# A change to a kernel

A Trainium2 kernel in raw Bass. Each change is traced through the code before it is run; then its result is given, and at the end why.

## The inputs

From the reference program:

~~~python
D_MODEL = 1024
BATCH = 1
SEQ = 128
DEPTH = 2
DEC_BATCH = 1
DEC_SEQ = 1024
PAST_LEN = 128
GRID_W = 64
N_MIXERS = 3
N_SC = len(range(0, DEPTH, N_MIXERS))
N_MLA = len(range(1, DEPTH, N_MIXERS))
N_HY = len(range(2, DEPTH, N_MIXERS))
D_FF = 4 * D_MODEL
MOD_CHUNKS = 6
EPS = 1e-6
N_HEADS = 16
QK_NOPE = 64
ROPE_DIM = 32
AXIS_ROPE = ROPE_DIM // 2
QK_DIM = QK_NOPE + ROPE_DIM
V_DIM = 64
Q_RANK = 384
KV_RANK = 256
ROPE_THETA = 10000.0
Q_BLOCK = 128
HY_EMB = 33
HY_BANDS = (HY_EMB - 1) // 2
HY_ORDER = 64
HY_TARGET = 1e-2
HY_FAST = 0.3
HY_SLOW = 1.5
kernel_name = 'hybrid_conv_mla_hyena_diffusion_step'
F32 = jnp.float32
~~~

The reference program's inputs, by name, type and shape:

~~~text
x_prompt: float32 [1, 128, 1024]
x_sample: float32 [1, 1024, 1024]
cache_ckv: float32 [1, 1, 128, 256]
cache_kpe: float32 [1, 1, 128, 32]
c: float32 [1, 1024]
c_ctx: float32 [1024]
norm1_g: float32 [2, 1024]
norm2_g: float32 [2, 1024]
mod_w: float32 [2, 1024, 6144]
mod_b: float32 [2, 6144]
mlp_w1: float32 [2, 1024, 4096]
mlp_w2: float32 [2, 4096, 1024]
sc_w_in: float32 [1, 1024, 3072]
sc_conv_w: float32 [1, 3, 1024]
sc_conv_b: float32 [1, 1024]
sc_w_out: float32 [1, 1024, 1024]
mla_w_dq: float32 [1, 1024, 384]
mla_q_norm_g: float32 [1, 384]
mla_w_uq: float32 [1, 384, 1536]
mla_w_dkv: float32 [1, 1024, 288]
mla_kv_norm_g: float32 [1, 256]
mla_w_ukv: float32 [1, 256, 2048]
mla_qn_g: float32 [1, 96]
mla_kn_g: float32 [1, 96]
mla_w_o: float32 [1, 1024, 1024]
hy_w_in: float32 [0, 1024, 3072]
hy_conv_w: float32 [0, 3, 3072]
hy_conv_b: float32 [0, 3072]
hy_f_w0: float32 [0, 33, 64]
hy_f_b0: float32 [0, 64]
hy_f_w1: float32 [0, 64, 64]
hy_f_b1: float32 [0, 64]
hy_f_w2: float32 [0, 64, 64]
hy_f_b2: float32 [0, 64]
hy_f_w3: float32 [0, 64, 2048]
hy_sin_freq: float32 [0, 64]
hy_bias: float32 [0, 1024]
hy_w_out: float32 [0, 1024, 1024]
~~~

## The kernel

This version passes the check below. Parts that the changes do not touch are left out, as marked.

~~~python
from contextlib import ExitStack
import concourse.bass as bass
from concourse import mybir
from concourse.alu_op_type import AluOpType as ALU
ACT = mybir.ActivationFunctionType
AX_X = mybir.AxisListType.X
F32 = mybir.dt.float32
F32R = mybir.dt.float32r
ds = bass.ds
P = 128
D = 1024
KT = D // P
NS, NP = 1024, 128
N = NS + NP
NT = N // P
TB = 384
BANK = 512
# ... lines 18 to 24 left out
HEADS, NOPE, ROPE, QK, VD = 16, 64, 32, 96, 64
QR, KVR = 384, 256
QT, CT = QR // P, KVR // P
KEYS = N + 128
KTILES = KEYS // P
PROMPT_K, CACHE_K = 8, 9
PAIRS = HEADS // 2
# ... lines 32 to 34 left out
WSLOT = 1024
LAYERS = 2
STEPS = 19
STEP = [(k, q * 512, 512, q) for q in range(2) for k in (0, 1, 2, 3, 4, 5, 6, 7, CACHE_K)] + [(PROMPT_K, NS, NP, 2)]
PR = 3
LAG = 3
SPLIT_AT = 4
TURN_Q, TURN_K = STEPS - 2, STEPS
MAX_B, MAX_A = 1, TURN_K + 3
# ... lines 44 to 50 stand in the diff
BLOCKS_IN, BLOCKS_OUT, BLOCKS_CHUNK = 3 * KT, KT, 2 * HT
MLP_BLOCKS = CHUNKS * BLOCKS_CHUNK
B_IN = 0
B_OUT = B_IN + BLOCKS_IN
B_MLP0 = B_OUT + BLOCKS_OUT
B_LAT = B_MLP0 + MLP_BLOCKS
B_ATT = B_LAT + QT + CT + 1
# ... lines 58 to 62 left out
for _name, _rows in (("norm1_g", 2 * KT), ("norm2_g", 2 * KT), ("conv_w", 3 * KT), ("conv_b", KT),
                     ("c", KT), ("c_ctx", KT), ("q_norm_g", QT), ("kv_norm_g", CT), ("qn_col", 1), ("kn_col", 1)):
    VEC[_name] = (_row, _row + _rows)
    _row += _rows
# ... lines 67 to 73 stand in the diff
def block_stages(b):
    if B_ATT <= b < B_WO:
        return 0
    for start in (B_MLP0, B_MLP1):
        if start <= b < start + MLP_BLOCKS:
            return 1 if (b - start) % BLOCKS_CHUNK < HT else 2
    return 1
NORM_STAGES = {B_IN: 1, B_MLP0: 1, B_LAT: 1, B_LAT + QT + 1: 1, B_ATT: 1, B_MLP1: 1}
# ... lines 82 to 95 stand in the diff
    def enter(self, i, **step):
        self.i, self.step, self.entered = i, step, dict(self.at)
    def leave(self, turns):
        for k, n in self.step.items():
            assert self.at[k] - self.entered[k] == n, (k, self.at[k] - self.entered[k], n)
            self.at[k] = self.entered[k] + n * turns
        for k in self.at:
            assert k in self.step or self.at[k] == self.entered[k], k
        self.i, self.step = None, {}
    def count(self, key, back=0, f=lambda n: n):
        n = self.at[key] - back
        v = f(n)
        if self.i is None or not self.step.get(key):
            return v
        return self.i * (f(n + self.step[key]) - v) + v
def build(nc, T, outs):
    y_t, new_ckv, new_kpe = outs
    with ExitStack() as ctx:
# ... lines 114 to 118 left out
        def new(name, shape, dt=F32):
# ... lines 120 to 146 left out
        kpe_sq = new("kpe_sq", [P, KTILES])
# ... lines 148 to 151 left out
        w_hi = [new(f"w_hi{s}", [P, WSLOT], F32R) for s in range(2)]
        w_lo = [new(f"w_lo{s}", [P, WSLOT], F32R) for s in range(2)]
# ... lines 154 to 180 left out
        k_tok = new("k_tok", [P, KTILES, 2, QK])
        v_hi = new("v_hi", [P, KTILES, 3 * VD], F32R)
        v_lo = new("v_lo", [P, KTILES, 3 * VD], F32R)
# ... lines 184 to 193 left out
        ssq = new("ssq", [P, 2 * NT + 2 * KTILES])
# ... lines 195 to 197 left out
        ps = nc.alloc_psum_tensor("ps", [P, 8 * BANK], F32)
        def bank(k, n=BANK):
# ... lines 200 to 202 left out
        def mean_ps(s):
            b0 = (3 * (s % 2) + 2) * BANK + TB
# ... lines 205 to 210 left out
        mod_prod = ps[:, 6 * BANK:8 * BANK]
        shift_ps = ps[:, 6 * BANK:6 * BANK + 2 * KT]
        def cols3(tile):
# ... lines 214 to 219 stand in the diff
        w_loaded = [sem(f"w_loaded{s}") for s in range(2)]
        m_loaded = [sem(f"m_loaded{s}") for s in range(2)]
# ... lines 222 to 259 left out
        unit_done = sem("unit_done")
        unit_hi = sem("unit_hi")
        unit_sq = sem("unit_sq")
        pool_self = sem("pool_self")
        rotated = sem("rotated")
        unit_free = sem("unit_free")
        max_mm = sem("max_mm")
        max_free = sem("max_free")
        ssq_done = sem("ssq_done")
# ... lines 269 to 281 left out
        def _(sp):
            L = Place(b=0, m=FIRST_MODS)
            def load(index, words=WSLOT):
                s = L.at["b"] % 2
                src = wall[ds(index, 1), :, 0:words].rearrange("a p n -> p (a n)")
                sp.lower_ap_dma(src)
                if L.i is not None or L.at["b"] >= 2:
                    sp.wait_ge(w_lo_done, L.count("b", 1))
                sp.dma_start(w_raw[s][:, 0:words], src).then_inc(w_loaded[s], 16)
                L.at["b"] += 1
            def load_mod(index):
# ... lines 293 to 295 left out
                if L.i is not None or L.at["m"] >= FIRST_MODS + 2:
                    sp.wait_ge(mod_done, L.count("m", 1))
                sp.dma_start(mod_raw[s][:, :], src).then_inc(m_loaded[s], 16)
                L.at["m"] += 1
            sp.dma_start(vec[:, :], T["vecs"]).then_inc(vec_loaded, 16)
            sp.dma_start(ident[:, :], T["ident"]).then_inc(const_in, 16)
            sp.dma_start(mod_bias[:, :], T["mod_bias"]).then_inc(const_in, 16)
            def load_x(j):
                sp.dma_start(x[:, j, :], T["x_t"][:, j, :]).then_inc(x_loaded[j], 16)
            def load_shift(k):
                sp.dma_start(mod_shift[:, k, :], T["mod_cols"][k]).then_inc(shift_loaded[k], 16)
            def load_scale(k):
                sp.dma_start(mod_scale[:, k, :], T["scale_rows"][k]).then_inc(scale_loaded[k], 16)
# ... lines 309 to 328 left out
            sp.dma_start(kpe[:, CACHE_K, :], T["cache_kpe"][0, 0]).then_inc(gains_in, 16)
            sp.dma_start(g_q[:, :], T["mla_qn_g"].to_broadcast([P, QK])).then_inc(gains_in, 16)
            sp.dma_start(g_k[:, :], T["mla_kn_g"].to_broadcast([P, QK])).then_inc(gains_in, 16)
# ... lines 332 to 351 left out
            if LAYERS > 1:
                load(B_LAT)
                load(B_LAT + 1)
                sp.wait_ge(mod_done, 2 * MODS)
                sp.dma_start(trig[:, :, :, :], T["trig"]).then_inc(gains_in, 16)
                sp.wait_ge(stage_done, stages_through(B_LAT - 1))
# ... lines 358 to 368 stand in the diff
                sp.dma_start(x[:, :, :], x_dram).then_inc(x_back, 16)
                with sp.Fori(1, KT // 2) as i:
                    L.enter(i - 1, b=2)
# ... lines 372 to 375 left out
            for j in range(KT):
                sp.wait_ge(stage_free, STAGES - KT + j + 1)
                sp.dma_start(y_t[:, j, :], x[:, j, :]).then_inc(y_stored, 16)
            sp.wait_ge(y_stored, 16 * KT)
        @block.gpsimd
        def _(pool):
# ... lines 382 to 386 left out
            def split_lo(words=WSLOT):
                s = L.at["b"] % 2
                pool.wait_ge(w_hi_done, L.count("b", -1))
                pool.tensor_tensor(w_lo[s][:, 0:words], w_raw[s][:, 0:words], w_hi[s][:, 0:words].bitcast(F32),
                                   ALU.subtract).then_inc(w_lo_done, 1)
                L.at["b"] += 1
# ... lines 393 to 398 left out
            def p_low(head, j):
                n = NP if j == STEPS - 1 else BANK
                s = (head * STEPS + j) % PR
                pool.wait_ge(p_hi_done, A.count("j", -1))
# ... lines 403 to 410 stand in the diff
                    for s in range(2):
                        ins = pool.tensor_tensor(halves(rot_b[:, :, :])[:, :, :, s, :], halves(qr)[:, :, :, 1 - s, :],
                                                 halves(rot_sin[:, :, :])[:, :, :, s, :], ALU.mult)
                    ins.then_inc(pool_self, 1)
                    pool.wait_ge(pool_self, A.count("n", -1))
                    ins = pool.tensor_tensor(qr, rot_a[:, :, :], rot_b[:, :, :], ALU.add)
                    if h == 0:
                        ins.then_inc(pool_self, 1)
                        pool.wait_ge(pool_self, A.count("n", -2))
# ... lines 420 to 426 stand in the diff
            if LAYERS > 1:
                split_lo(block_words(B_ATT))
                split_lo(block_words(B_ATT + 1))
                pool.wait_ge(h_lo_done, 4 * KT + QT + CT)
                pool.wait_ge(x_spilled, 16)
                done = {}
                for part, value, signal in ((v_hi[:, :, VD:2 * VD], 1.0, p_free), (v_lo[:, :, VD:2 * VD], 0.0, p_free),
                                            (qT_lo[0][QK:QROWS, :], 0.0, p_free),
                                            (qT_lo[1][QK:QROWS, :], 0.0, arena_ready),
                                            (kT_lo[0][QK:QROWS, :], 0.0, o_free), (kT_lo[1][QK:QROWS, :], 0.0, o_free),
                                            (kT_hi[0][QK:QROWS, :], 1.0, o_free),
                                            (kT_hi[1][QK:QROWS, :], 1.0, arena_ready)):
# ... lines 439 to 454 stand in the diff
                    L.leave(PAIRS - 1)
                for head in range(2):
                    for j in range(STEPS):
# ... lines 458 to 461 left out
        def _(act):
# ... lines 463 to 465 left out
            def split_hi(words=WSLOT):
                b = L.at["b"]
                s = b % 2
                act.wait_ge(w_loaded[s], L.count("b", 0, raw_loaded))
                if B_ATT <= b - 2 < B_WO:
                    act.wait_ge(unit_done, L.count("b", 2, attention_released))
                elif L.i is not None or b >= 2:
                    act.wait_ge(stage_done, L.count("b", 2, stages_through))
                act.activation(w_hi[s][:, 0:words], w_raw[s][:, 0:words], ACT.Copy).then_inc(w_hi_done, 1)
                L.at["b"] += 1
            def square(src, t, width):
                if L.i is not None or L.at["acc"] >= 2:
                    act.wait_ge(acc_done, L.count("acc", 1))
                act.activation(tmp[t][:, 0:N], src, ACT.Square, scale=width ** -0.5).then_inc(sq_done, 1)
                L.at["acc"] += 1
            def rms(src, n, width):
# ... lines 482 to 487 left out
                act.activation(cols3(rstd[:, :]), stage_ps(L.at["s"]), ACT.Copy).then_inc(stage_free, 1)
# ... lines 489 to 511 left out
            def chunk(split_last=True, squares=False):
                for k in range(2 * HT):
                    if k < HT:
# ... lines 515 to 518 left out
                        act.activation(hid_hi[:, k, :], tmp[1][:, 0:N], ACT.Copy).then_inc(hid_hi_done, 1)
# ... lines 520 to 527 left out
            def mlp(layer):
# ... lines 529 to 532 left out
                last = layer == LAYERS - 1
# ... lines 534 to 539 left out
            for j in range(KT):
                if j == 2:
                    act.wait_ge(row_mm, 1)
                    act.activation(cond_row[:, :, :].rearrange("p c n -> p (c n)"), ps[:, 0:2 * D],
                                   ACT.Copy).then_inc(row_out, 1)
# ... lines 545 to 551 left out
            def in_blocks(last=False):
                for k in range(6):
                    if k % 3 == 0:
                        act.wait_ge(stage_done, L.count("s", 1))
                        act.wait_ge(stage_free, L.count("s"))
                        act.activation(cols3(tmp[0][:, 0:N]), stage_ps(L.at["s"]), ACT.Copy).then_inc(stage_free, 1)
# ... lines 558 to 566 left out
            for j in range(KT):
# ... lines 568 to 572 left out
                act.activation(h_hi[:, j, :], v32[:, j, :], ACT.Copy).then_inc(h_hi_done, 1)
# ... lines 574 to 576 left out
            if LAYERS > 1:
                def latent_high(hi, t, n):
                    for j in range(n):
                        act.wait_ge(t_done, C["t"] + 1)
                        act.activation(hi[:, j, :], t[:, j, :], ACT.Copy).then_inc(h_hi_done, 1)
# ... lines 582 to 605 left out
                act.wait_ge(turn_out, len(groups(NT, 4)))
                act.dma_start(new_kpe[0, 0], kpe[:, PROMPT_K, :]).then_inc(new_stored, 16)
                def unit_high(out, in_):
# ... lines 609 to 619 stand in the diff
                    unit_high(qT_hi[s][0:QK, a * P:z * P], ps[0:QK, b0:b0 + (z - a) * P])
                def turn_keys(k, s, i):
                    a, z = groups(KTILES, 4)[i]
                    b0 = unit_ps(k)
                    act.wait_ge(unit_done, A.count("u", -1))
                    act.activation(kT_hi[s][0:QK, a * P:z * P], ps[0:QK, b0:b0 + (z - a) * P], ACT.Identity,
                                   scale=g_col[0:QK, 0:1]).then_inc(unit_hi, 1)
                    A.at["u"] += 1
                def turn_part(k, keys):
                    for i in range(3):
                        if keys:
                            turn_keys(k + 3 + i, 0, i)
                        else:
                            turn_queries(k + i, 0, i)
                def expanded(k, out, n, shape):
                    b0 = unit_ps(k)
                    rows_ = ps[:, b0:b0 + n]
                    act.wait_ge(unit_done, A.count("u", -1))
                    act.activation(out, shape(rows_), ACT.Copy)
                    act.activation(rows_, rows_, ACT.Square).then_inc(unit_sq, 1)
                    A.at["u"] += 1
                def q_unit(k, i):
                    a, z = groups(NT, 2)[i]
                    expanded(k, q_tok[:, a:z, :, :].rearrange("p t h n -> p (t h n)"), (z - a) * 2 * QK, lambda v: v)
                def k_unit(k, i):
                    a, z = groups(KTILES, 4)[i]
                    expanded(k, k_tok[:, a:z, :, 0:NOPE], (z - a) * 2 * NOPE,
                             lambda v: v.rearrange("p (t h n) -> p t h n", h=2, n=NOPE))
                def qk_units(k):
                    for i in range(5):
# ... lines 650 to 667 stand in the diff
                    A.at["r"] += 1
                def step(head, j):
                    n = NP if j == STEPS - 1 else BANK
                    pos = head * STEPS + j
                    s = pos % PR
                    act.wait_ge(s_mm, A.count("j", -1))
                    act.wait_ge(p_free, A.count("j", 1 - PR if pos < 2 else -1))
                    act.activation(p32[s][:, 0:n], bank(3 + pos % 2, n), ACT.Exp, scale=SCALE).then_inc(p_exp, 1)
                    act.wait_ge(p_exp, A.count("j", -1))
                    act.activation(p_hi[s][:, 0:n], p32[s][:, 0:n], ACT.Copy).then_inc(p_hi_done, 1)
                    A.at["j"] += 1
                def output(head, qb, p):
# ... lines 680 to 684 left out
                    act.wait_ge(p_free, A.count("p", 0, lambda n: 2 * STEPS * n + done))
# ... lines 686 to 688 left out
                    act.activation(sums[to, cols], pv_ps(g, of, n), ACT.Copy).then_inc(o_free, 1)
                def pair(last, p):
                    for pos in range(2 * STEPS):
# ... lines 692 to 711 stand in the diff
                        if pos in (14, STEPS + 9 + LAG):
                            output(head, 0, p)
# ... lines 714 to 718 left out
                act.wait_ge(x_spilled, 16)
                qk_units(0)
# ... lines 721 to 727 stand in the diff
                    A.enter(p, j=2 * STEPS, u=U_PAIR, r=1, p=1)
                    pair(False, p)
# ... lines 730 to 737 left out
        def _(pe):
# ... lines 739 to 746 left out
            def stage(w0, tiles, src, ready=None, free=None):
                s, slot = L.at["s"], L.at["b"] % 2
# ... lines 749 to 761 left out
            def weights(ahead=0):
                pe.wait_ge(w_lo_done, L.count("b", -1 - ahead))
            def skewed_blocks(ready):
                for k in range(KT + SKEW):
                    for n in range(2):
# ... lines 767 to 769 left out
                        s, slot = L.at["s"] + n, (L.at["b"] + n) % 2
# ... lines 771 to 825 left out
            def first_down_block():
                weights()
                slot = L.at["b"] % 2
# ... lines 829 to 897 left out
            if LAYERS > 1:
# ... lines 899 to 915 left out
                def unit(k):
                    back = 0 if k == 0 else 2
                    if A.i is not None or A.at["u"] > back:
                        pe.wait_ge(unit_free, A.count("u", back))
                    return unit_ps(k)
                def unit_end(ins):
                    ins.then_inc(unit_done, 1)
                    A.at["u"] += 1
                def q_unit(k, i):
                    if i == 0:
                        weights()
                    a, z = groups(NT, 2)[i]
                    b0 = unit(k)
                    for t in range(a, z):
                        out = ps[:, b0 + (t - a) * 2 * QK:b0 + (t - a + 1) * 2 * QK]
                        for kt in range(QT):
                            cols = slice(kt * 2 * QK, (kt + 1) * 2 * QK)
                            ins = three([(out, 0)], kt, kt == 0, kt == QT - 1,
                                        [r[:, kt, t * P:(t + 1) * P] for r in (ql_hi, ql_lo)],
                                        [lambda _, w=w: w[:, cols] for w in (w_hi[0], w_lo[0])])
                    unit_end(ins)
                def qk_units(k):
# ... lines 938 to 961 stand in the diff
                    for t in range(a, z):
                        ins = pe.transpose(ps[0:QK, b0 + (t - a) * P:b0 + (t - a + 1) * P],
                                           src[:, t, head, :], ident[:, :])
                    unit_end(ins)
                def turn_query(k, head, i):
                    turn_unit(k, head, q_tok, groups(NT, 4)[i])
                def turn_keys(k, head, i):
                    turn_unit(k, head, k_tok, groups(KTILES, 4)[i])
                def turn_part(k, keys):
                    if not keys:
                        pe.wait_ge(tok_ready, A.count("tok"))
                    for i in range(3):
                        if keys:
# ... lines 975 to 992 stand in the diff
                    if A.i is not None or A.at["m"] > 0:
                        pe.wait_ge(max_free, A.count("m", back))
                    keys = [(PROMPT_K * P, P, 0)] if t == NT - 1 else [
# ... lines 996 to 1001 left out
                def max_unit(k):
                    pe.wait_ge(max_free, A.count("m"))
                    b0 = unit(k)
                    unit_end(pe.transpose(ps[0:NT, b0:b0 + P], row_max[:, :], ident[:, :]))
                def scores(pos, ahead=LAG, reused=True):
                    head, j = divmod(pos, STEPS)
                    kt, q0, n, _ = STEP[j]
                    if j == 0:
                        pe.wait_ge(unit_free, A.count("u"))
                    if reused:
                        pe.wait_ge(p_exp, A.count("j", 1 - ahead))
# ... lines 1013 to 1016 left out
                def values(pos):
                    head, j = divmod(pos, STEPS)
                    kt, _, n, qb = STEP[j]
                    g = head * 3 + qb
                    first, last = j in (0, 9, 18), j in (8, 17, 18)
# ... lines 1022 to 1026 left out
                                [lambda _, r=r: r[pos % PR][:, 0:n] for r in (p_hi, p_lo)])
                    ins.then_inc(p_free, 1)
                    A.at["j"] += 1
# ... lines 1030 to 1045 stand in the diff
                            if off == 0 and 0 <= t < NT and not (last and s == 0):
                                max_tile(s, t)
                    for pos in range(2 * STEPS):
                        if pos + LAG < 2 * STEPS:
                            scores(pos + LAG)
                        maxima(2 * pos)
# ... lines 1052 to 1060 stand in the diff
                                max_unit(k + U_TURN)
                    if not last:
                        for pos in range(LAG - 1):
# ... lines 1064 to 1086 left out
        def _(dve):
# ... lines 1088 to 1094 left out
            def shifts_out():
                dve.wait_ge(mod_mm, KT)
                dve.tensor_tensor(mod[:, 0:KT, :], shift_ps.rearrange("p (k c) -> p k c", c=2),
                                  mod_bias[:, 0:KT].unsqueeze(2).to_broadcast([P, KT, 2]), ALU.add).then_inc(mod_done, KT)
                L.at["m"] += KT
            def first_gain(k):
                dve.wait_ge(scale_loaded[k], 16)
                raw, slot = mod_scale[:, k, :], k % 2
# ... lines 1103 to 1107 left out
                dve.tensor_scalar(gain[:, 0, k, :], mod_acc[:, slot, :], scale_bias[:, k:k + 1],
                                  vec[:, g0 + k:g0 + k + 1], ALU.add, ALU.mult).then_inc(mod_done, 1)
# ... lines 1110 to 1140 left out
            def mod_next(index):
                slot = L.at["m"] % 2
                dve.wait_ge(m_loaded[slot], L.count("m", 0, lambda n: 16 * ((n - FIRST_MODS) // 2 + 1)))
# ... lines 1144 to 1148 left out
                dve.tensor_scalar(mod[:, ds(index, 1), :].rearrange("p a c -> p (a c)"), mod_acc[:, slot, :],
                                  mod_bias[:, ds(index, 1)], None, ALU.add).then_inc(mod_done, 1)
# ... lines 1151 to 1159 left out
            def add_square(t):
# ... lines 1161 to 1163 left out
                dve.tensor_tensor(tmp[2][:, 0:N], tmp[2][:, 0:N], tmp[t][:, 0:N], ALU.add).then_inc(acc_done, 1)
# ... lines 1165 to 1203 left out
            def low_rows(dst, src, hi, first, end):
                for j in range(first, end):
                    C["h"] += 1
                    dve.wait_ge(h_hi_done, C["h"])
                    dve.tensor_tensor(dst[:, j, :], src[:, j, :], hi[:, j, :].bitcast(F32),
                                      ALU.subtract).then_inc(h_lo_done, 1)
# ... lines 1210 to 1230 left out
            def chunk(gate, m0, squares=False):
                for k in range(2 * HT):
                    if k < HT:
# ... lines 1234 to 1244 left out
                        dve.tensor_tensor(hid_lo[:, k, :], tmp[1][:, 0:N], hid_hi[:, k, :].bitcast(F32),
                                          ALU.subtract).then_inc(hid_lo_done, 1)
# ... lines 1247 to 1330 left out
            if LAYERS > 1:
# ... lines 1332 to 1390 left out
                def unit_out(ins):
                    ins.then_inc(unit_free, 1)
                    A.at["u"] += 1
                def unit_low(out, in_, hi):
                    A.at["hi"] += 1
# ... lines 1396 to 1406 stand in the diff
                    unit_low(qT_lo[s][0:QK, a * P:z * P], ps[0:QK, b0:b0 + (z - a) * P], qT_hi[s][0:QK, a * P:z * P])
                def turn_keys(k, s, i):
                    a, z = groups(KTILES, 4)[i]
                    b0 = unit_ps(k)
                    A.at["hi"] += 1
                    dve.wait_ge(unit_hi, A.count("hi"))
                    unit_out(dve.scalar_tensor_tensor(kT_lo[s][0:QK, a * P:z * P], ps[0:QK, b0:b0 + (z - a) * P],
                                                      g_col[0:QK, 0:1], kT_hi[s][0:QK, a * P:z * P].bitcast(F32),
                                                      ALU.mult, ALU.subtract))
                def turn_units(k, s):
                    for i in range(3):
                        turn_queries(k + i, s, i)
                    for i in range(3):
                        turn_keys(k + 3 + i, s, i)
                def unit_sums(k, first, rows_, n):
                    A.at["sq"] += 1
                    dve.wait_ge(unit_sq, A.count("sq"))
                    b0 = unit_ps(k)
                    unit_out(dve.tensor_reduce(ssq[:, first:first + rows_],
                                               ps[:, b0:b0 + rows_ * n].rearrange("p (r n) -> p r n", n=n), AX_X, ALU.add))
# ... lines 1427 to 1456 stand in the diff
                    r = r_tok[:, 0:2 * NT].rearrange("p (t h) -> p t h", h=2)[:, :, h]
                    dve.tensor_tensor(q, q, r.unsqueeze(2).to_broadcast([P, NT, QK]), ALU.mult)
# ... lines 1459 to 1464 left out
                def token_scale(part):
# ... lines 1466 to 1469 left out
                    elif part < 3:
                        if part == 1:
                            A.at["rot"] += 1
                            dve.wait_ge(rotated, A.count("rot"))
# ... lines 1474 to 1480 left out
                def max_out(t, first=0):
                    n = NP if t == NT - 1 else NS + P
                    dve.wait_ge(max_mm, A.count("m", -1))
                    dve.tensor_reduce(row_max[:, t:t + 1], ps[:, first:first + n], AX_X, ALU.max).then_inc(max_free, 1)
                    A.at["m"] += 1
                def max_rows(k, s):
                    dve.wait_ge(unit_done, A.count("u", -1))
                    b0 = unit_ps(k)
                    unit_out(dve.scalar_tensor_tensor(
                        qT_hi[s][QK:QROWS, :].rearrange("r (t n) -> r t n", n=P),
                        ps[0:NT, b0:b0 + P].unsqueeze(1).to_broadcast([NT, NT, P]), -1.0,
                        ident[0:NT, 0:NT].unsqueeze(2).to_broadcast([NT, NT, P]), ALU.mult, ALU.mult))
                def over_sums(piece, p):
# ... lines 1494 to 1500 left out
                    if piece in (1, 3, 4):
                        ins.then_inc(sums_used, 1)
# ... lines 1503 to 1530 stand in the diff
                    dve.memset(sums[:, qb * BANK:min((qb + 1) * BANK, N)], 1.0).then_inc(sums_used, 1)
                qk_units(0)
# ... lines 1533 to 1535 left out
                for t in range(NT):
                    max_out(t, t % 2 * 5 * BANK)
# ... lines 1538 to 1544 stand in the diff
                    A.leave(PAIRS - 2)
                def high_row(j):
                    dve.tensor_copy(h_hi[:, j, :], o32[:, j, :]).then_inc(h_hi_done, 1)
                pair(False, True, PAIRS - 1, PAIRS - 2)
                dve.wait_ge(sums_used, 3 * PAIRS)
# ... lines 1550 to 1556 left out
                dve.wait_ge(sums_used, 3 + 3 * PAIRS)
# ... lines 1558 to 1564 left out
def groups(n, size):
    return [(a, min(a + size, n)) for a in range(0, n, size)]
def halves(ap):
    return ap.rearrange("p t (a s d) -> p t a s d", a=2, s=2)
def v_cols(t, a, z):
    return t[:, a:z, :].rearrange("p t (g n) -> p t g n", g=3)[:, :, 0:3:2, :]
def constants():
    import numpy as np
    grid_w, axis, theta = 64, ROPE // 2, np.float32(10000.0)
    pos = np.arange(NS)
# ... lines 1575 to 1584 left out
def blocks_of(np, w, n=P):
    k, m = w.shape
    return w.reshape(k // P, P, m // n, n).transpose(2, 1, 0, 3).reshape(m // n, P, k // P * n)
def padded(np, blocks):
    out = np.zeros((len(blocks), P, WSLOT), np.float32)
    out[:, :, :blocks.shape[2]] = blocks
    return out
def laid_out(np, a):
# ... lines 1593 to 1596 left out
    win = blocks_of(np, a["sc_w_in"][0]).reshape(3, KT, P, WSLOT)[[1, 2, 0]].transpose(1, 0, 2, 3)
    dkv = a["mla_w_dkv"][0]
# ... lines 1599 to 1605 stand in the diff
    mods = a["mod_w"].transpose(0, 2, 1).reshape(2 * MODS, P, D)
    vecs = [a["norm1_g"], a["norm2_g"], a["sc_conv_w"][0], a["sc_conv_b"], a["c"], a["c_ctx"], a["mla_q_norm_g"],
# ... lines 1608 to 1631 left out
    for i, (shape, dtype) in enumerate(_OUTS):
# ... lines 1633 to 1639 left out
~~~

## The check

Each version is built for the chip and then run in the instruction-level simulator with its race detector on. The run must end, and the outputs must be finite and agree with the reference within bounds. A version can fail by a data race, a semaphore race, a deadlock, NaN or inf, wrong values, a read of memory that it has not written, or a refusal by the build. The simulator fills memory that was never written with NaN and refuses most reads of bytes that still belong to an earlier tile.

## Change 1, to the kernel above

~~~diff
--- before.py
+++ after.py
@@ -44,7 +44,6 @@
 ROWS_B, ROWS_A = MAX_B + 13, MAX_A + 12
 MLP_MODS = (0, 2, 3, 4, 5, 6)
 SKEW = 2
-QUERY_UNITS = 5
 ROWS_FREE = 5
 FIRST_SHIFTS, FIRST_GAINS = 3, 2
 DOWN_ORDER = [(0, 0), (0, 1), (0, 2), (1, 0), (1, 1), (0, 3), (1, 2), (1, 3)]
@@ -67,7 +66,7 @@
 VROWS = _row
 def block_words(b):
     if B_ATT <= b < B_WO:
-        return QT * 2 * QK + CT * 2 * NOPE if (b - B_ATT) % 2 == 0 else CT * 2 * VD
+        return CT * 2 * (VD + NOPE) if (b - B_ATT) % 2 else QT * 2 * QK + (CT * 2 * NOPE if b == B_ATT else 0)
     return WSLOT
 def raw_loaded(b):
     return 16 * (b // 2 + 1)
@@ -82,14 +81,18 @@
 def stages_through(b):
     return sum(block_stages(k) for k in range(0, b + 1)) + sum(n for k, n in NORM_STAGES.items() if k <= b)
 STAGES = 2 + stages_through(B_END - 1)
-U_V, U_TURN, U_QK, U_MAX = 3, 6, 8, 1
-U_PAIR = U_V + U_TURN + U_QK + U_MAX + U_TURN + U_MAX
+U_VK, U_TURN, U_Q, U_K, U_MAX = 5, 6, 5, 3, 1
+U_HEAD = U_VK + U_TURN + U_Q
+U_PAIR = U_HEAD + U_MAX + U_TURN + U_MAX
+U_QK = U_Q + U_K
 U_LEAD = U_QK + U_TURN + U_MAX
+VK_ORDER = (("k", 0), ("vk", 0), ("k", 1), ("vk", 1), ("k", 2), ("vk", 2), ("q", 0), ("vk", 3), ("q", 1), ("vk", 4),
+            ("q", 2))
 def attention_released(b):
     p, odd = divmod(b - B_ATT, 2)
     if odd:
-        return U_LEAD + p * U_PAIR + 2 * U_V - 1
-    return U_QK if p == 0 else U_LEAD + (p - 1) * U_PAIR + U_V + U_TURN + U_QK
+        return U_LEAD + p * U_PAIR + VK_ORDER.index(("vk", U_VK - 1)) + 1
+    return U_QK if p == 0 else U_LEAD + (p - 1) * U_PAIR + U_HEAD
 class Place:
     def __init__(self, **at):
         self.at, self.step, self.i = dict(at), {}, None
@@ -214,6 +217,9 @@
             return tile.rearrange("p (t n) -> p t n", t=3)
         def unit_ps(k):
             return k % 3 * BANK
+        def vk_ps(k):
+            unit = ps[:, unit_ps(k):unit_ps(k) + BANK].rearrange("p (t s h n) -> p t s h n", t=2, s=2, h=2)
+            return unit[:, :, 0, :, :], unit[:, :, 1, :, :]
         def pv_ps(g, rows_, n):
             return ps[rows_, (5 + g % 3) * BANK:(5 + g % 3) * BANK + n]
         SEGS = ((0, NS, 0), (NS, N, 1))
@@ -358,11 +364,13 @@
                 sp.dma_start(ckv[:, :, N:KEYS], T["cache_t"]).then_inc(cache_loaded, 16)
                 for k in range(2, QT + CT + 1):
                     load(B_LAT + k)
-                with sp.Fori(0, PAIRS) as p:
-                    L.enter(p, b=2)
-                    load(p * 2 + B_ATT, block_words(B_ATT))
+                load(B_ATT, block_words(B_ATT))
+                load(B_ATT + 1, block_words(B_ATT + 1))
+                with sp.Fori(1, PAIRS) as p:
+                    L.enter(p - 1, b=2)
+                    load(p * 2 + B_ATT, block_words(B_ATT + 2))
                     load(p * 2 + (B_ATT + 1), block_words(B_ATT + 1))
-                    L.leave(PAIRS)
+                    L.leave(PAIRS - 1)
                 load(B_WO)
                 load(B_WO + 1)
                 sp.wait_ge(sums_used, 3 + 3 * PAIRS)
@@ -403,8 +411,8 @@
                 pool.tensor_tensor(p_lo[s][:, 0:n], p32[s][:, 0:n], p_hi[s][:, 0:n].bitcast(F32),
                                    ALU.subtract).then_inc(p_lo_done, 1)
                 A.at["j"] += 1
-            def rotate():
-                pool.wait_ge(unit_sq, A.count("sq", -QUERY_UNITS))
+            def rotate(ready, units):
+                pool.wait_ge(unit_sq, A.count("sq", -ready))
                 for h in range(2):
                     qr = q_tok[:, :, h, NOPE:QK]
                     pool.tensor_tensor(rot_a[:, :, :], qr, rot_cos[:, :, :], ALU.mult)
@@ -420,7 +428,7 @@
                     else:
                         ins.then_inc(rotated, 1)
                     A.at["n"] += 2 - h
-                A.at["sq"] += U_QK
+                A.at["sq"] += units
             split_pairs(B_LAT // 2)
             if LAYERS > 1:
                 split_pairs((B_ATT - B_LAT) // 2)
@@ -439,16 +447,16 @@
                     pool.memset(part.bitcast(F32), value).then_inc(signal, 1)
                     done[signal.name] = done.get(signal.name, 0) + 1
                     pool.wait_ge(signal, done[signal.name])
-                rotate()
-                split_lo(block_words(B_ATT))
+                rotate(U_Q, U_QK)
+                split_lo(block_words(B_ATT + 2))
                 with pool.Fori(0, PAIRS - 1) as p:
                     L.enter(p, b=2)
-                    A.enter(p, j=2 * STEPS, sq=U_QK, n=3)
+                    A.enter(p, j=2 * STEPS, sq=U_VK + U_Q, n=3)
                     for head in range(2):
                         for j in range(STEPS):
                             p_low(head, j)
                             if head == 0 and j == LAG - 1:
-                                rotate()
+                                rotate(U_VK + U_Q, U_VK + U_Q)
                             if j == SPLIT_AT:
                                 split_lo(block_words(B_ATT + 1) if head == 0 else WSLOT)
                     A.leave(PAIRS - 1)
@@ -609,11 +617,15 @@
                     act.wait_ge(unit_done, A.count("u", -1))
                     act.activation(out, in_, ACT.Copy).then_inc(unit_hi, 1)
                     A.at["u"] += 1
-                def v_unit(k, i):
-                    a, z = groups(KTILES, 4)[i]
-                    b0 = unit_ps(k)
-                    unit_high(v_cols(v_hi, a, z), ps[:, b0:b0 + (z - a) * 2 * VD].rearrange(
-                        "p (t h n) -> p t h n", h=2, n=VD))
+                def vk_unit(k, i, keys):
+                    a, z = groups(KTILES, 2)[i]
+                    values, rows_ = vk_ps(k)
+                    act.wait_ge(unit_done, A.count("u", -1))
+                    act.activation(v_cols(v_hi, a, z), values, ACT.Copy).then_inc(unit_hi, 1)
+                    if keys:
+                        act.activation(k_tok[:, a:z, :, 0:NOPE], rows_, ACT.Copy)
+                        act.activation(rows_, rows_, ACT.Square).then_inc(unit_sq, 1)
+                    A.at["u"] += 1
                 def turn_queries(k, s, i):
                     a, z = groups(NT, 4)[i]
                     b0 = unit_ps(k)
@@ -650,18 +662,17 @@
                         q_unit(k + i, i)
                     for i in range(3):
                         k_unit(k + 5 + i, i)
-                def value_and_turn():
-                    for i in range(3):
-                        v_unit(2 * i, i)
-                        turn_queries(2 * i + 1, 1, i)
-                def expand_and_turn(k):
-                    for i in range(3):
-                        q_unit(k + 2 * i, i)
-                        turn_keys(k + 2 * i + 1, 1, i)
-                    for i in (3, 4):
-                        q_unit(k + 3 + i, i)
-                    for i in range(3):
-                        k_unit(k + 8 + i, i)
+                def values_and_keys(last):
+                    for k, (kind, i) in enumerate(VK_ORDER):
+                        if kind == "vk":
+                            vk_unit(k, i, not last)
+                        elif kind == "k":
+                            turn_keys(k, 1, i)
+                        else:
+                            turn_queries(k, 1, i)
+                def queries(k):
+                    for i in range(U_Q):
+                        q_unit(k + i, i)
                 def token_rstd():
                     act.wait_ge(ssq_done, A.count("r", -1))
                     act.activation(r_tok[:, :], ssq[:, :], ACT.Sqrt, bias=eps[:, 0:1], scale=1.0 / QK).then_inc(r_root, 1)
@@ -692,20 +703,16 @@
                         head, j = divmod(pos, STEPS)
                         step(head, j)
                         if pos == LAG - 2:
-                            value_and_turn()
-                        if pos == LAG - 1:
-                            if last:
-                                for i in range(3):
-                                    turn_keys(2 * U_V + i, 1, i)
-                            else:
-                                expand_and_turn(2 * U_V)
-                                token_rstd()
+                            values_and_keys(last)
+                        if pos == LAG - 1 and not last:
+                            queries(U_VK + U_TURN)
+                            token_rstd()
                         if pos == ROWS_B:
                             A.at["u"] += U_MAX
                         if pos == TURN_Q + LAG and not last:
-                            turn_part(U_V + U_TURN + U_QK + U_MAX, False)
+                            turn_part(U_HEAD + U_MAX, False)
                         if pos == TURN_K + LAG and not last:
-                            turn_part(U_V + U_TURN + U_QK + U_MAX, True)
+                            turn_part(U_HEAD + U_MAX, True)
                             A.at["u"] += U_MAX
                         if j == SPLIT_AT and not last:
                             split_hi(block_words(B_ATT + 1) if head == 0 else WSLOT)
@@ -721,7 +728,7 @@
                 token_rstd()
                 turn_part(U_QK, False)
                 turn_part(U_QK, True)
-                split_hi(block_words(B_ATT))
+                split_hi(block_words(B_ATT + 2))
                 A.at["u"] += U_MAX
                 with act.Fori(0, PAIRS - 1) as p:
                     L.enter(p, b=2)
@@ -938,24 +945,38 @@
                     for i in range(5):
                         q_unit(k + i, i)
                     kv_units(k + 5, 0, QT * 2 * QK)
-                def kv_unit(k, slot, w0, i):
-                    a, z = groups(KTILES, 4)[i]
-                    b0 = unit(k)
+                def expand_latents(b0, tiles, weight):
+                    a, z = tiles
+                    n = weight(w_hi, 0).shape[1] * NOPE
                     for t in range(a, z):
-                        out = ps[:, b0 + (t - a) * 2 * VD:b0 + (t - a + 1) * 2 * VD].rearrange(
-                            "p (h n) -> p h n", h=2)
+                        out = ps[:, b0 + (t - a) * n:b0 + (t - a + 1) * n].rearrange("p (h n) -> p h n", n=NOPE)
                         for kt in range(CT):
                             ins = three([(out, 0)], kt, kt == 0, kt == CT - 1,
                                         [r[:, kt, t * P:(t + 1) * P] for r in (ckv_hi, ckv_lo)],
-                                        [lambda _, w=w: w[:, w0:w0 + 2 * CT * VD].rearrange(
-                                            "p (h k n) -> p h k n", h=2, k=CT)[:, :, kt, :]
-                                         for w in (w_hi[slot], w_lo[slot])])
+                                        [lambda _, w=w: weight(w, kt) for w in (w_hi, w_lo)])
+                    return ins
+                def kv_units(k, slot, w0):
+                    def weight(w, kt):
+                        return w[slot][:, w0:w0 + 2 * CT * NOPE].rearrange("p (h k n) -> p h k n", h=2, k=CT)[:, :, kt, :]
+                    for i in range(U_K):
+                        unit_end(expand_latents(unit(k + i), groups(KTILES, 4)[i], weight))
+                    L.at["b"] += 1
+                def vk_unit(k, i, keys):
+                    if i == 0:
+                        weights()
+                    heads = 4 if keys else 2
+                    def weight(w, kt):
+                        return w[1][:, 0:heads * CT * VD].rearrange("p (h k n) -> p h k n", h=heads, k=CT)[:, :, kt, :]
+                    a, z = groups(KTILES, 2)[i]
+                    b0 = unit(k)
+                    if keys:
+                        ins = expand_latents(b0, (a, z), weight)
+                    else:
+                        for t in range(a, z):
+                            ins = expand_latents(b0 + (t - a) * 4 * VD, (t, t + 1), weight)
                     unit_end(ins)
-                    if i == 2:
+                    if i == U_VK - 1:
                         L.at["b"] += 1
-                def kv_units(k, slot, w0):
-                    for i in range(3):
-                        kv_unit(k + i, slot, w0, i)
                 def turn_unit(k, head, src, tiles):
                     a, z = tiles
                     b0 = unit(k)
@@ -975,18 +996,19 @@
                             turn_keys(k + 3 + i, 0, i)
                         else:
                             turn_query(k + i, 0, i)
-                def value_and_turn():
+                def values_and_keys(last):
                     pe.wait_ge(tok_ready, A.count("tok"))
-                    for i in range(3):
-                        kv_unit(2 * i, 1, 0, i)
-                        turn_query(2 * i + 1, 1, i)
-                def expand_and_turn(k):
-                    for i in range(3):
-                        q_unit(k + 2 * i, i)
-                        turn_keys(k + 2 * i + 1, 1, i)
-                    for i in (3, 4):
-                        q_unit(k + 3 + i, i)
-                    kv_units(k + 8, 0, QT * 2 * QK)
+                    for k, (kind, i) in enumerate(VK_ORDER):
+                        if kind == "vk":
+                            vk_unit(k, i, not last)
+                        elif kind == "k":
+                            turn_keys(k, 1, i)
+                        else:
+                            turn_query(k, 1, i)
+                def queries(k):
+                    for i in range(U_Q):
+                        q_unit(k + i, i)
+                    L.at["b"] += 1
                 def max_tile(s, t, first=0, back=0):
                     if t == 0:
                         pe.wait_ge(unit_free, A.count("u"))
@@ -1030,16 +1052,12 @@
                     if last:
                         A.at["g"] += 1
                 def pair(last):
-                    weights()
-                    value_and_turn()
+                    values_and_keys(last)
                     scores(LAG - 1, LAG - 1)
-                    if last:
-                        for i in range(3):
-                            turn_keys(2 * U_V + i, 1, i)
-                    else:
-                        expand_and_turn(2 * U_V)
+                    if not last:
+                        queries(U_VK + U_TURN)
                         A.at["tok"] += 1
-                    pe.wait_ge(unit_free, A.count("u", 4 if last else U_QK + 4))
+                    pe.wait_ge(unit_free, A.count("u", 1 if last else U_Q + 1))
                     def maxima(half):
                         for s, start in ((1, MAX_B), (0, MAX_A)):
                             t, off = divmod(half - 2 * start, 3)
@@ -1052,9 +1070,9 @@
                         values(pos)
                         maxima(2 * pos + 1)
                         if pos == ROWS_B:
-                            max_unit(U_V + U_TURN + U_QK)
+                            max_unit(U_HEAD)
                         if not last:
-                            k = U_V + U_TURN + U_QK + U_MAX
+                            k = U_HEAD + U_MAX
                             if pos in (TURN_Q, TURN_K):
                                 turn_part(k, pos == TURN_K)
                             if pos == ROWS_A:
@@ -1396,11 +1414,6 @@
                     dve.wait_ge(unit_hi, A.count("hi"))
                     unit_out(dve.tensor_tensor(out, in_, hi.bitcast(F32), ALU.subtract))
                 A.at["hi"] = A.at["sq"] = A.at["rot"] = 0
-                def v_unit(k, i):
-                    a, z = groups(KTILES, 4)[i]
-                    b0 = unit_ps(k)
-                    unit_low(v_cols(v_lo, a, z), ps[:, b0:b0 + (z - a) * 2 * VD].rearrange(
-                        "p (t h n) -> p t h n", h=2, n=VD), v_cols(v_hi, a, z))
                 def turn_queries(k, s, i):
                     a, z = groups(NT, 4)[i]
                     b0 = unit_ps(k)
@@ -1427,30 +1440,44 @@
                 def q_unit(k, i):
                     a, z = groups(NT, 2)[i]
                     unit_sums(k, 2 * a, 2 * (z - a), QK)
+                def add_rotary_squares():
+                    dve.wait_ge(unit_free, A.count("u"))
+                    sk = ssq[:, 2 * NT:].rearrange("p (t h) -> p t h", h=2)
+                    return dve.tensor_tensor(sk, sk, kpe_sq[:, :].unsqueeze(2).to_broadcast([P, KTILES, 2]), ALU.add)
                 def k_units(k):
                     for i, (a, z) in enumerate(groups(KTILES, 4)):
                         unit_sums(k + i, 2 * NT + 2 * a, 2 * (z - a), NOPE)
-                    dve.wait_ge(unit_free, A.count("u"))
-                    sk = ssq[:, 2 * NT:].rearrange("p (t h) -> p t h", h=2)
-                    dve.tensor_tensor(sk, sk, kpe_sq[:, :].unsqueeze(2).to_broadcast([P, KTILES, 2]),
-                                      ALU.add).then_inc(ssq_done, 1)
+                    add_rotary_squares().then_inc(ssq_done, 1)
                 def qk_units(k):
                     for i in range(5):
                         q_unit(k + i, i)
                     k_units(k + 5)
-                def value_and_turn():
-                    for i in range(3):
-                        v_unit(2 * i, i)
-                        turn_queries(2 * i + 1, 1, i)
-                def expand_and_turn(k, before):
-                    for i in range(3):
-                        q_unit(k + 2 * i, i)
-                        turn_keys(k + 2 * i + 1, 1, i)
-                    for i in (3, 4):
-                        q_unit(k + 3 + i, i)
+                def vk_unit(k, i, keys):
+                    a, z = groups(KTILES, 2)[i]
+                    values, rows_ = vk_ps(k)
+                    A.at["hi"] += 1
+                    dve.wait_ge(unit_hi, A.count("hi"))
+                    ins = dve.tensor_tensor(v_cols(v_lo, a, z), values, v_cols(v_hi, a, z).bitcast(F32), ALU.subtract)
+                    if keys:
+                        A.at["sq"] += 1
+                        dve.wait_ge(unit_sq, A.count("sq"))
+                        ins = dve.tensor_reduce(ssq[:, 2 * NT + 2 * a:2 * NT + 2 * z].rearrange("p (t h) -> p t h", h=2),
+                                                rows_, AX_X, ALU.add)
+                    unit_out(ins)
+                def values_and_keys(last):
+                    for k, (kind, i) in enumerate(VK_ORDER):
+                        if kind == "vk":
+                            vk_unit(k, i, not last)
+                        elif kind == "k":
+                            turn_keys(k, 1, i)
+                        else:
+                            turn_queries(k, 1, i)
+                def queries(k, before):
+                    for i in range(U_Q):
+                        q_unit(k + i, i)
                         if i == 3 and before is not None:
                             over_sums(2, before)
-                    k_units(k + 8)
+                    add_rotary_squares().then_inc(ssq_done, 1)
                 rk = r_tok[:, 2 * NT:].rearrange("p (t h) -> p t h", h=2)
                 def scale_queries(h):
                     q = q_tok[:, :, h, :]
@@ -1503,28 +1530,26 @@
                     if piece == 4:
                         A.at["g"] += 6
                 def pair(first, last, p, before):
-                    value_and_turn()
+                    values_and_keys(last)
                     if not last:
-                        expand_and_turn(2 * U_V, before)
+                        queries(U_VK + U_TURN, before)
                     else:
-                        for i in range(3):
-                            turn_keys(2 * U_V + i, 1, i)
                         over_sums(2, before)
                     for t in range(NT):
                         max_out(t)
                         if not last and 2 <= t < NT - 1:
                             token_scale(t - 2)
-                    max_rows(U_V + U_TURN + U_QK, 1)
+                    max_rows(U_HEAD, 1)
                     if not last:
                         token_scale(NT - 3)
                     if not first:
                         for piece in range(3, 5):
                             over_sums(piece, before)
                     if not last:
-                        turn_units(U_V + U_TURN + U_QK + U_MAX, 0)
+                        turn_units(U_HEAD + U_MAX, 0)
                         for t in range(NT):
                             max_out(t)
-                        max_rows(U_V + U_TURN + U_QK + U_MAX + U_TURN, 0)
+                        max_rows(U_HEAD + U_MAX + U_TURN, 0)
                         for piece in range(2):
                             over_sums(piece, p)
                 for qb in range(3):
@@ -1538,7 +1563,7 @@
                 max_rows(U_QK + U_TURN, 0)
                 pair(True, False, 0, None)
                 with dve.Fori(1, PAIRS - 1) as p:
-                    A.enter(p - 1, u=U_PAIR, g=6, m=2 * NT, r=1, hi=U_V + 2 * U_TURN, sq=U_QK, rot=1)
+                    A.enter(p - 1, u=U_PAIR, g=6, m=2 * NT, r=1, hi=U_VK + 2 * U_TURN, sq=U_VK + U_Q, rot=1)
                     S.enter(p - 1, n=5 + 1)
                     pair(False, False, p, p - 1)
                     S.leave(PAIRS - 2)
@@ -1599,7 +1624,8 @@
     lat = [blocks_of(np, a["mla_w_dq"][0]), blocks_of(np, dkv[:, 0:KVR]), blocks_of(np, dkv[:, KVR + ROPE - P:])]
     uq = blocks_of(np, a["mla_w_uq"][0], 2 * QK)
     ukv = a["mla_w_ukv"][0].reshape(CT, P, PAIRS, 2, 2, VD).transpose(4, 2, 1, 3, 0, 5).reshape(2, PAIRS, P, 2 * CT * VD)
-    att = np.stack([padded(np, np.concatenate([uq, ukv[0]], 2)), padded(np, ukv[1])], 1)
+    ahead = np.concatenate([ukv[0][1:], np.zeros_like(ukv[0][:1])])
+    att = np.stack([padded(np, np.concatenate([uq, ukv[0]], 2)), padded(np, np.concatenate([ukv[1], ahead], 2))], 1)
     wall = np.concatenate([win.reshape(-1, P, WSLOT), blocks_of(np, a["sc_w_out"][0]), mlp(0), *lat,
                            att.reshape(-1, P, WSLOT), blocks_of(np, a["mla_w_o"][0]), mlp(1)])
     assert len(wall) == B_END
~~~

### Trace

1. Hunks in order:
 - `QUERY_UNITS` is removed.
 - `block_words`: B_ATT takes 576+256=832 words, other even blocks 576, odd blocks 2·2·128=512.
 - Unit constants become U_VK=5, U_Q=5, U_K=3, U_HEAD=5+6+5=16, U_PAIR=16+1+6+1=24, with `VK_ORDER` and a new `attention_released`.
 - `vk_ps` views one of banks 0-2 as (t, s, h, n).
 - SP: the first two attention loads are peeled from the Fori.
 - Pool: `rotate(ready, units)`, and a new size for one split.
 - ACT: `v_unit` becomes `vk_unit`, which writes v_hi, k_tok and squares in PSUM; the order of units changes.
 - PE: `expand_latents`, a two-tile `vk_unit`, and a new `unit_free` wait.
 - DVE: `vk_unit` writes v_lo and ssq; `add_rotary_squares` is split out; step counts change.
 - Host: each odd block holds V of pair p and K of pair p+1.

2. Weight layout. The odd block is `np.concatenate([ukv[1], ahead], 2)`, 256+256 words, each (h k n). The PE view `"p (h k n) -> p h k n", h=heads` with heads=4 gives h=0,1 as V and h=2,3 as K. One tile is 4·64=256 columns and two tiles fill 512, one bank. `vk_ps` reads t=2, s=2, h=2, n=64, which matches. For the last pair, heads=2 and the output base is `b0 + (t - a) * 4 * VD`, so the values land at the same columns. `ahead` shifts by one pair: pair 0 gets K from B_ATT, pair 1 from B_ATT+1. Correct.

3. Words loaded against words split. B_ATT+1 is loaded and split at 512. B_ATT+2 is loaded at 576 and split first at 576. Inside the loop the even block is split at WSLOT=1024, so columns 576-1023 of w_raw hold older loaded bytes. They are written bytes, and no query matmul reads past 576. Closed.

4. Does w_hi get overwritten early? The first loop split has b=B_ATT+3, so it uses `attention_released(B_ATT+1)` = U_LEAD + index(vk4)+1 = U_LEAD+10; vk4 is unit index 9. The second has b-2=B_ATT+2, giving U_LEAD+16, after all five query units. Each advances by U_PAIR per trip. Splitting B_ATT+2 waits for U_QK=8. PE: `kv_units` advances b to B_ATT+1, vk4 to B_ATT+2, `queries` to B_ATT+3; that is two per pair. The counts agree.

5. Is k_tok overwritten before head 1's keys have been turned? The order is k0, vk0, k1, vk1, k2, vk2, q0, vk3, q1, vk4, q2. k0 reads tiles 0-3 and vk0/vk1 write 0-3; k1 reads 4-7 and vk2/vk3 write 4-7; k2 reads 8-9 and vk4 writes 8-9. ACT's `act.wait_ge(unit_done, A.count("u", -1))` for each vk unit comes after the matching transpose on PE, whose matmuls complete in order. Closed.

6. Are head 1's scaled keys ready now that they are turned first? `tok_ready` is waited for first; its increment is in lines left out. In addition, k=0 has `back = 0`, so `unit_free` must include the previous `max_rows`, which DVE issues after every `token_scale` part. VectorE is a strict FIFO. No early read follows.

7. V before values: after 11+5 units PE waits with back U_Q+1=6, that is base+10, which includes vk4. On the last pair, 11-1=10. `max_tile` at t=0 still waits for all of `unit_free`, covering q2 and the query units.

8. Counters. unit_hi per middle pair: 5 vk + 6 + 6 = 17 = `U_VK + 2 * U_TURN`. unit_sq: 5+5=10, as Pool's `A.enter` and DVE's have it. The lead has 8 squares and Pool waits for 5, then stands at 8; in pair 0 it waits for 18. Units: 11+5+1+6+1=24. max_unit uses k=16 and later k+U_TURN=23 on PE, and DVE uses 16 and 23. The last pair makes 11 units plus one on all three engines.

9. Could the longer chain of units block? ACT finishes steps 0 and 1 before `values_and_keys`; PE has issued those scores in the previous pair's tail or in the lead. Then PE issues scores(2), ACT runs step 2, then queries. Pool's `p_low(0,2)` precedes its rotate and needs only step 2. No cycle appears in the printed lines.

10. Operands. The DVE subtract has one PSUM input and one from SBUF. The reduce reads [P,2,2,64] into [P,2,2]. Copy and Square are fp32 writes, legal in PSUM. ssq columns 18+2a to 18+2z get one writer per vk unit, and `add_rotary_squares` waits for `unit_free` before reading them.

11. Who touches the bank inside one vk unit? ACT issues `act.activation(v_cols(v_hi, a, z), values, ACT.Copy).then_inc(unit_hi, 1)`, then, with no wait, `act.activation(k_tok[...], rows_, ACT.Copy)` and `act.activation(rows_, rows_, ACT.Square).then_inc(unit_sq, 1)`. DVE does `dve.wait_ge(unit_hi, ...)`, then `dve.tensor_tensor(v_cols(v_lo, a, z), values, ...)`. `values` and `rows_` lie in the same 2 KiB bank on all 128 partitions. For vk0, k=1: bank 1, values at columns 0-127 and 256-383, rows_ at 128-255 and 384-511.

12. Does anything order them? unit_hi fires after the first Copy only. DVE's wait for `unit_sq` comes after the subtract, and ACT has no wait on DVE between its Copy and Square. So DVE's PSUM read runs beside ACT's read and then its write in bank 1. The bytes are disjoint, but the Trainium skill, under PSUM, states that two engines on one bank and quadrant collide whatever the columns, ScalarE with VectorE included, and that the guard must be by bank. About 256 elements per partition on each side make the overlap likely.

13. Did the old code have this overlap? `v_unit` had one ACT access and then DVE; `expanded` signalled only after Square, its last access. In both, ACT had left the bank before DVE entered it. The overlap is new, in every vk unit with `keys` true, from pair 0 on. The last pair, with no key part, is free of it.

14. Ranking. Layout, counts, weight slots and k_tok reuse all close. The one open fault is the unordered ACT and DVE use of one bank in vk0 of pair 0. The values would stay right if only bytes counted, so the doubt is whether the detector judges by bank; by bank, it reports a conflict there. The forecast is a data race of the PSUM-bank kind.

Verdict before the run: it fails with a data race (chance of passing: 38 in 100).

### Result

The version failed with a data race.

~~~text
PsumBankConflict: PSUM bank conflict (core 0): DVE READ(ps) and the earlier Activation WRITE(ps) both use PSUM bank 1, partitions 0-31, and nothing orders them: the earlier instruction is Activation instruction #314 and engine DVE is only synchronized with Activation instructions through #312.
Prior Instruction I-1572 : ACT Activation out=[dt.float32@ps_set+640:[[4096, 128], [256, 2], [1, 128]]] in=[dt.float32@ps_set+640:[[4096, 128], [256, 2], [1, 128]], 0, 1, 0] func=ActivationFunctionType.Square  update:S[unit_sq]++1
Current Instruction I-10406 : DVE TensorTensor wait:S[unit_hi]>=8 out=[dt.float32r@v_lo_106_set:[[1920, 128], [192, 2], [128, 2], [1, 64]]] in=[dt.float32@ps_set+512:[[4096, 128], [256, 2], [1, 128]], dt.float32@v_hi_105_set:[[1920, 128], [192, 2], [128, 2], [1, 64]]] op=AluOpType.subtract 
~~~

## Trying a fix

Step 12 found it: the ACT Square (#314, ps+640) and the DVE subtract (ps+512, waiting only `unit_hi` >= 8) share bank 1 in vk0; DVE is synchronized through #312. The subtract needs `unit_sq` first, as `expanded` already signals only after its Square.

~~~diff
--- before.py
+++ after.py
@@ -1458,8 +1458,9 @@
                     A.at["hi"] += 1
                     dve.wait_ge(unit_hi, A.count("hi"))
-                    ins = dve.tensor_tensor(v_cols(v_lo, a, z), values, v_cols(v_hi, a, z).bitcast(F32), ALU.subtract)
                     if keys:
                         A.at["sq"] += 1
                         dve.wait_ge(unit_sq, A.count("sq"))
+                    ins = dve.tensor_tensor(v_cols(v_lo, a, z), values, v_cols(v_hi, a, z).bitcast(F32), ALU.subtract)
+                    if keys:
                         ins = dve.tensor_reduce(ssq[:, 2 * NT + 2 * a:2 * NT + 2 * z].rearrange("p (t h) -> p t h", h=2),
                                                 rows_, AX_X, ALU.add)
~~~

`unit_sq` is raised by the last ACT access of the bank, so both DVE instructions of a vk unit now follow all three ACT ones. No count changes, and ACT waits for nothing from DVE between its Copy and Square, so the moved wait closes no cycle. The last pair still waits for `unit_hi` alone, which is its only ACT access. The remaining risk is a fault that this first conflict hid, in the left-out lines or in later pairs. Chance of passing: 86 in 100.

The patched version passed the check.

The run confirms the cause: with the subtract behind `unit_sq` the whole check passes, though the patched version was not run on a chip. The patch cures the fault, because in a unit with keys DVE enters the bank only after ACT's last access. Issuing the `v_hi` Copy, which raises `unit_hi`, last on ACT would also order them.

## Why change 1 failed

The Trainium skill's PSUM page gives the rule: two engines must be ordered by bank and quadrant, not by address. Before the change, `v_unit` had one ACT access, and `expanded` signalled only after its last, so each signal that DVE waited for also meant that ACT had left the bank.

A chip would be harmed if the accesses overlap (not run): the page reports `PSUM_COLLISION` and mostly wrong data for colliding reads.

The trace in hindsight. The verdict before the run was right. Steps 11 and 12 decided it and hold: the bank, the disjoint columns and the early signal are as they say.

Step 10 is loose in one place: of the ACT instructions in `vk_unit` only the Square writes PSUM, while the two Copies write `v_hi` (F32R) and `k_tok` outside it. Step 6 left the `tok_ready` increment open because its lines are left out, and step 9's claim about earlier scores rests partly on left-out bodies.

The result settles step 14's doubt: for two engines in PSUM, the detector judges by bank and partitions, not by bytes. The patched version has the same layout, counts and unit order, so its pass does not contradict the closures in steps 2 to 10.

To carry over. When one engine's unit in a PSUM bank is split into several accesses with an early signal, check that every access of the other engine to the same bank and quadrant is ordered, before or after, against each of them, even where the columns are disjoint. Here that means waiting for the last of them.
